# Rework of the kernel's final scatter and layer norm, and a reschedule of the end of the light-only expert job

A Trainium2 kernel in raw Bass, reviewed for correctness before it was run.

## The reference

~~~python
import jax, jax.numpy as jnp
from jax import lax
import numpy as np
D_MODEL = 1024
BATCH = 1
SEQ = 256
DEPTH = 2
GRID_W = 64
CTX_LEN = 256
N_HEADS = 16
QK_NOPE = 64
QK_ROPE = 32
ROPE_FREQS = QK_ROPE // 4
V_HEAD = 64
Q_LORA = 256
KV_LORA = 128
ROPE_THETA = 10000.0
ATTN_DIM = N_HEADS * V_HEAD
SM_SCALE = (QK_NOPE + QK_ROPE) ** -0.5
Q_BLOCK = 128
F_GROUPS = 4
F_GROUP_DIM = 128
FOURIER_DIM = F_GROUPS * F_GROUP_DIM
OFF_KV = Q_LORA
OFF_KR = OFF_KV + KV_LORA
OFF_F = OFF_KR + QK_ROPE
OFF_G = OFF_F + FOURIER_DIM
IN_COLS = OFF_G + 2 * D_MODEL
D_FF = 2816
N_EXPERTS = 8
TOP_K = 2
D_FF_EXPERT = 3584
N_DENSE = (DEPTH + 1) // 2
N_MOE = DEPTH // 2
ALPHA = (2 * DEPTH) ** 0.25
BETA = (8 * DEPTH) ** -0.25
LN_EPS = 1e-6
RMS_EPS = 1e-6
kernel_name = "hybrid_mla_fnet_moe_diffusion_block"
def _layer_norm_f32(x):
    xf = x.astype(jnp.float32)
    mu = jnp.mean(xf, axis=-1, keepdims=True)
    var = jnp.mean(jnp.square(xf - mu), axis=-1, keepdims=True)
    return (xf - mu) * lax.rsqrt(var + LN_EPS)
def ln_affine(x, g, b):
    return (_layer_norm_f32(x) * g + b).astype(x.dtype)
def ln_modulate(x, shift, scale):
    return (_layer_norm_f32(x) * (1.0 + scale) + shift).astype(x.dtype)
def rms_norm(x, g):
    xf = x.astype(jnp.float32)
    y = xf * lax.rsqrt(jnp.mean(jnp.square(xf), axis=-1, keepdims=True) + RMS_EPS)
    return (y * g).astype(x.dtype)
def axial_rope_tables(n_tokens):
    n_rows = n_tokens // GRID_W
    rows = jnp.repeat(jnp.arange(n_rows), GRID_W)
    cols = jnp.tile(jnp.arange(GRID_W), n_rows)
    pos = jnp.stack([rows, cols], axis=-1).astype(jnp.float32)
    inv_freq = 1.0 / (ROPE_THETA ** (jnp.arange(ROPE_FREQS, dtype=jnp.float32) / ROPE_FREQS))
    ang = pos[..., None] * inv_freq
    return jnp.cos(ang), jnp.sin(ang)
def rope_2d(x, cos, sin):
    xs = x.reshape(x.shape[:-1] + (2, 2, ROPE_FREQS))
    x1, x2 = xs[..., 0, :], xs[..., 1, :]
    c, s = cos.astype(x.dtype), sin.astype(x.dtype)
    out = jnp.stack([x1 * c - x2 * s, x2 * c + x1 * s], axis=-2)
    return out.reshape(x.shape)
def mla_queries(proj, g_q, w_uq, rope):
    lead = proj.shape[:-1]
    q = (rms_norm(proj[..., :Q_LORA], g_q) @ w_uq).reshape(lead + (N_HEADS, QK_NOPE + QK_ROPE))
    qn, qr = q[..., :QK_NOPE], q[..., QK_NOPE:]
    if rope is not None:
        cos, sin = rope
        qr = rope_2d(qr, cos[:, None], sin[:, None])
    return qn, qr
def mla_keys(kv_proj, g_kv, w_uk, w_uv, rope):
    lead = kv_proj.shape[:-1]
    ckv = rms_norm(kv_proj[..., :KV_LORA], g_kv)
    kr = kv_proj[..., KV_LORA:]
    kn = (ckv @ w_uk).reshape(lead + (N_HEADS, QK_NOPE))
    v = (ckv @ w_uv).reshape(lead + (N_HEADS, V_HEAD))
    if rope is not None:
        cos, sin = rope
        kr = rope_2d(kr, cos, sin)
    return kn, kr, v
def attend(qn, qr, kn, kr, v):
    s = jnp.einsum('bqhd,bkhd->bhqk', qn, kn) + jnp.einsum('bqhr,bkr->bhqk', qr, kr)
    p = jax.nn.softmax(s.astype(jnp.float32) * SM_SCALE, axis=-1).astype(v.dtype)
    return jnp.einsum('bhqk,bkhd->bqhd', p, v)
def latent_attention(qn, qr, kn_all, kr_all, v_all):
    b, n = qn.shape[:2]
    nb = n // Q_BLOCK
    def to_blocks(t):
        return jnp.moveaxis(t.reshape((b, nb, Q_BLOCK) + t.shape[2:]), 1, 0)
    out = lax.map(lambda qs: attend(qs[0], qs[1], kn_all, kr_all, v_all), (to_blocks(qn), to_blocks(qr)))
    return jnp.moveaxis(out, 0, 1).reshape(b, n, ATTN_DIM)
def fourier_mix(u):
    b, n, _ = u.shape
    ug = u.reshape(b, n, F_GROUPS, F_GROUP_DIM).astype(jnp.float32)
    z = jnp.fft.fft2(ug, axes=(1, 3), norm="ortho")
    return jnp.real(z).astype(u.dtype).reshape(b, n, FOURIER_DIM)
def mixer_out(proj, attn, w_ao, w_fo, w_out):
    four = fourier_mix(proj[..., OFF_F:OFF_G])
    g_a = jax.nn.sigmoid(proj[..., OFF_G:OFF_G + D_MODEL])
    g_f = jax.nn.sigmoid(proj[..., OFF_G + D_MODEL:])
    merged = g_a * (attn @ w_ao) + g_f * (four @ w_fo)
    return merged @ w_out
def swiglu(h, wg, wu, wd):
    return (jax.nn.silu(h @ wg) * (h @ wu)) @ wd
def moe_ffn(h, w_router, b_router, wg, wu, wd):
    shape = h.shape
    t = h.reshape(-1, shape[-1])
    logits = (t @ w_router).astype(jnp.float32) + b_router.astype(jnp.float32)
    top_v, top_i = lax.top_k(logits, TOP_K)
    w = jax.nn.softmax(top_v, axis=-1)
    combine = jnp.sum(jax.nn.one_hot(top_i, N_EXPERTS, dtype=jnp.float32) * w[..., None], axis=1).astype(h.dtype)
    out = jnp.zeros_like(t)
    for e in range(N_EXPERTS):
        out = out + combine[:, e:e + 1] * swiglu(t, wg[e], wu[e], wd[e])
    return out.reshape(shape)
def setup_inputs(seed: int = 0) -> dict:
    key = jax.random.key(seed)
    ks = jax.random.split(key, 32)
    def nrm(k, shape, scale):
        return jax.random.normal(k, shape, jnp.float32) * scale
    D = D_MODEL
    return {
        "x": nrm(ks[0], (BATCH, SEQ, D), 1.0),
        "c": nrm(ks[1], (BATCH, D), 1.0),
        "ctx": nrm(ks[2], (BATCH, CTX_LEN, D), 1.0),
        "c_ctx": nrm(ks[3], (D,), 1.0),
        "w_mod": nrm(ks[4], (DEPTH, D, 6 * D), 0.5 * D ** -0.5),
        "b_mod": nrm(ks[5], (DEPTH, 6 * D), 0.02),
        "w_in": nrm(ks[6], (DEPTH, D, IN_COLS), D ** -0.5),
        "g_q": 1.0 + nrm(ks[7], (DEPTH, Q_LORA), 0.02),
        "w_uq": nrm(ks[8], (DEPTH, Q_LORA, N_HEADS * (QK_NOPE + QK_ROPE)), Q_LORA ** -0.5),
        "g_kv": 1.0 + nrm(ks[9], (DEPTH, KV_LORA), 0.02),
        "w_uk": nrm(ks[10], (DEPTH, KV_LORA, N_HEADS * QK_NOPE), KV_LORA ** -0.5),
        "w_uv": nrm(ks[11], (DEPTH, KV_LORA, N_HEADS * V_HEAD), BETA * KV_LORA ** -0.5),
        "w_ao": nrm(ks[12], (DEPTH, ATTN_DIM, D), ATTN_DIM ** -0.5),
        "w_fo": nrm(ks[13], (DEPTH, FOURIER_DIM, D), BETA * FOURIER_DIM ** -0.5),
        "w_out": nrm(ks[14], (DEPTH, D, D), BETA * D ** -0.5),
        "ln1_g": 1.0 + nrm(ks[15], (DEPTH, D), 0.02),
        "ln1_b": nrm(ks[16], (DEPTH, D), 0.02),
        "ln2_g": 1.0 + nrm(ks[17], (DEPTH, D), 0.02),
        "ln2_b": nrm(ks[18], (DEPTH, D), 0.02),
        "w_ff_gate": nrm(ks[19], (N_DENSE, D, D_FF), D ** -0.5),
        "w_ff_up": nrm(ks[20], (N_DENSE, D, D_FF), BETA * D ** -0.5),
        "w_ff_down": nrm(ks[21], (N_DENSE, D_FF, D), BETA * D_FF ** -0.5),
        "w_router": nrm(ks[22], (N_MOE, D, N_EXPERTS), D ** -0.5),
        "b_router": nrm(ks[23], (N_MOE, N_EXPERTS), 0.01),
        "w_e_gate": nrm(ks[24], (N_MOE, N_EXPERTS, D, D_FF_EXPERT), D ** -0.5),
        "w_e_up": nrm(ks[25], (N_MOE, N_EXPERTS, D, D_FF_EXPERT), BETA * D ** -0.5),
        "w_e_down": nrm(ks[26], (N_MOE, N_EXPERTS, D_FF_EXPERT, D), BETA * D_FF_EXPERT ** -0.5),
    }
def reference(x, c, ctx, c_ctx, w_mod, b_mod, w_in, g_q, w_uq, g_kv, w_uk, w_uv, w_ao, w_fo, w_out,
              ln1_g, ln1_b, ln2_g, ln2_b, w_ff_gate, w_ff_up, w_ff_down,
              w_router, b_router, w_e_gate, w_e_up, w_e_down):
    n_lat = x.shape[1]
    rope = axial_rope_tables(n_lat)
    def channel_mixer(h, l):
        i = l // 2
        if l % 2 == 0:
            return swiglu(h, w_ff_gate[i], w_ff_up[i], w_ff_down[i])
        return moe_ffn(h, w_router[i], b_router[i], w_e_gate[i], w_e_up[i], w_e_down[i])
    for l in range(DEPTH):
        last = l == DEPTH - 1
        mod_x = jnp.split(jax.nn.silu(c) @ w_mod[l] + b_mod[l], 6, axis=-1)
        mod_x = [m[:, None, :] for m in mod_x]
        mod_c = jnp.split(jax.nn.silu(c_ctx) @ w_mod[l] + b_mod[l], 6, axis=-1)
        sh1x, sc1x, gt1x, sh2x, sc2x, gt2x = mod_x
        sh1c, sc1c, gt1c, sh2c, sc2c, gt2c = mod_c
        h_x = ln_modulate(x, sh1x, sc1x)
        h_c = ln_modulate(ctx, sh1c, sc1c)
        proj_x = h_x @ w_in[l]
        qn_x, qr_x = mla_queries(proj_x, g_q[l], w_uq[l], rope)
        kn_x, kr_x, v_x = mla_keys(proj_x[..., OFF_KV:OFF_F], g_kv[l], w_uk[l], w_uv[l], rope)
        if last:
            kv_c = h_c @ w_in[l][:, OFF_KV:OFF_F]
        else:
            proj_c = h_c @ w_in[l]
            kv_c = proj_c[..., OFF_KV:OFF_F]
        kn_c, kr_c, v_c = mla_keys(kv_c, g_kv[l], w_uk[l], w_uv[l], None)
        attn_x = latent_attention(qn_x, qr_x,
                                  jnp.concatenate([kn_c, kn_x], axis=1),
                                  jnp.concatenate([kr_c, kr_x], axis=1),
                                  jnp.concatenate([v_c, v_x], axis=1))
        y_x = mixer_out(proj_x, attn_x, w_ao[l], w_fo[l], w_out[l])
        x = ln_affine(ALPHA * x + gt1x * y_x, ln1_g[l], ln1_b[l])
        if not last:
            qn_c, qr_c = mla_queries(proj_c, g_q[l], w_uq[l], None)
            attn_c = attend(qn_c, qr_c, kn_c, kr_c, v_c).reshape(ctx.shape[0], ctx.shape[1], ATTN_DIM)
            y_c = mixer_out(proj_c, attn_c, w_ao[l], w_fo[l], w_out[l])
            ctx = ln_affine(ALPHA * ctx + gt1c * y_c, ln1_g[l], ln1_b[l])
        f_x = channel_mixer(ln_modulate(x, sh2x, sc2x), l)
        x = ln_affine(ALPHA * x + gt2x * f_x, ln2_g[l], ln2_b[l])
        if not last:
            f_c = channel_mixer(ln_modulate(ctx, sh2c, sc2c), l)
            ctx = ln_affine(ALPHA * ctx + gt2c * f_c, ln2_g[l], ln2_b[l])
    return x
_drawn_inputs = setup_inputs
def setup_inputs(seed=0):
    import zlib
    import numpy as np
    out = dict(_drawn_inputs(seed))
    spreads = {}
    factors = {'ctx': 8.0,
     'c_ctx': 8.0,
     'b_mod': 8.0,
     'g_q': 8.0,
     'w_uq': 8.0,
     'g_kv': 8.0,
     'w_uk': 8.0,
     'w_uv': 6.343,
     'w_ao': 6.248,
     'b_router': 57.254}
    for name, (base, spread) in spreads.items():
        noise = np.random.default_rng([zlib.crc32(name.encode()), seed]).standard_normal(out[name].shape)
        drawn = base * np.exp(spread * noise) if base else spread * noise
        out[name] = __import__('jax').numpy.asarray(drawn.astype(out[name].dtype))
    for name, factor in factors.items():
        out[name] = (out[name] * factor).astype(out[name].dtype)
    return out
~~~

## The kernel before

This version passed the check below.

Parts that the change does not touch are left out, as marked.

~~~python
from contextlib import ExitStack
import numpy as np
import concourse.bass as bass
from concourse import mybir
ALU = mybir.AluOpType
ACT = mybir.ActivationFunctionType
AX = mybir.AxisListType
F32 = mybir.dt.float32
F32R = mybir.dt.float32r
I32 = mybir.dt.int32
U32 = mybir.dt.uint32
P = 128
D = 1024
KD = D // P
SEQ = 256
CTX = 256
NTOK = SEQ + CTX
TT = NTOK // P
DEPTH = 2
HEADS = 16
NOPE = 64
ROPE = 32
QK = NOPE + ROPE
VH = 64
Q_LORA = 256
KV_LORA = 128
FG = 4
FC = 128
HALF = SEQ // 2 + 1
OFF_KV = Q_LORA
OFF_KR = OFF_KV + KV_LORA
OFF_F = OFF_KR + ROPE
OFF_G = OFF_F + FG * FC
HEADS_SIZE = 8 * QK + 4 * NOPE + 4 * VH
D_FF = 2816
FT = D_FF // P
NE = 8
D_FE = 3584
SM_SCALE = float(QK) ** -0.5
ALPHA = float((2 * DEPTH) ** 0.25)
EPS = 1e-6
SLOTS = 4
SLOT = 2048
HIS = 3
SPLIT = ("heads", "ga", "gf", "ao", "fo", "out", "fg", "fu", "fd")
LO_DVE = SLOT * 3 // 4
NFC = D_FE // 512
JOB_CHUNKS = 6 * NFC
E_SLOTS = SLOTS + 2
assert JOB_CHUNKS % E_SLOTS == 0 and JOB_CHUNKS % HIS == 0
SECOND = P // 2
HEAVY = P + SECOND
MID = 2
FEW = {True: {"a": P // 4, "b": P // 4}, MID: {"a": P // 2, "b": P // 4}, False: {"b": P // 2}}
LIGHT = ("a", "b")
MID_SECOND = P // 4
ROWS = {True: (("second", 0, SECOND), ("a", SECOND, P // 4), ("b", SECOND + P // 4, P // 4)),
        MID: (("second", 0, MID_SECOND), ("b", MID_SECOND, P // 4), ("a", SECOND, P // 2)),
        False: (("second", 0, SECOND), ("b", SECOND, P // 2))}
ROW_OF = {two: {c: r0 for c, r0, _ in ROWS[two]} for two in ROWS}
KINDS = ("second", "a", "b")
FIRST_LIGHT = {two: min(ROW_OF[two][c] for c in FEW[two]) for two in ROWS}
NJOB = 2 * NE
NSLOT = 20
C_ID = 0
C_DFTC = C_ID + P
C_DFTT = C_DFTC + 2 * FC
C_COS = C_DFTT + 4 * SEQ
C_SIN = C_COS + NTOK
C_PERM = C_SIN + NTOK
C_SEL = C_PERM + P
C_ONE = C_SEL + 2
C_EPS = C_ONE + 1
C_END = C_EPS + 1
S_C = 0
S_GQ = S_C + 2 * KD
S_GKV = S_GQ + 2 * DEPTH
S_ROUTER = S_GKV + DEPTH
S_BMOD = S_ROUTER + KD * NE
S_END = S_BMOD + DEPTH * 6 * KD
R_IOTA = 0
R_TRI = R_IOTA + P
R_E = R_TRI + P
R_E8 = R_E + NSLOT
R_IOTAH = R_E8 + NJOB
R_IOTAQ = R_IOTAH + P
R_END = R_IOTAQ + P
# ... lines 88 to 95 left out
JOB_ORDER = job_chunks()
CHUNK_OF = {c: n for n, c in enumerate(JOB_ORDER)}
# ... lines 98 to 105 left out
BLOCKS = {True: block_order("aabababab" + "aabbb"), False: block_order("b" * NFC)}
BLOCKS[MID] = BLOCKS[True]
def expert_plan(two):
    after = [[] for _ in range(JOB_CHUNKS)]
    amid = [[] for _ in range(JOB_CHUNKS)]
    def put(t, *steps):
        after[t].extend(steps)
    def light(c, b, gate, up, down):
        put(gate, ("lgate", c, b))
        put(up, ("lup", c, b))
        amid[down].append(("lturn", c, b))
        put(down, ("ldown", c, b))
    put(0, ("gather",))
    put(1, ("outputs",))
    for n in range(4):
        put((4, 7, 8, 9)[n] if two else (3, 4, 6, 7)[n], ("scatter", n))
        put((19, 20, 21, 22)[n] if two else (15, 16, 18, 19)[n], ("next", n))
    put(10 if two else 8, ("turn_sel",))
    put(13 if two else 9, ("slot_w",))
    put(17 if two else 14, ("select",))
    for i, (c, b) in enumerate(BLOCKS[two]):
        if two:
            at = 3 * i + (i < NFC)
            light(c, b, at, at + 1, at + 2)
        else:
            light(c, b, 6 * b + 1, 6 * b + 2, 6 * b + 4)
    for fc in range(NFC):
        up = CHUNK_OF[("up", fc, 0)]
        put(up, ("sig", fc))
        if two:
            put(up + 1, ("sig2", fc))
        put(up + 2, ("act", fc))
    for fc in range(NFC):
        t = 6 * fc + 5 if fc < NFC - 1 else JOB_CHUNKS - 4
        put(t, ("turn", fc))
        if two:
            put(t + 1, ("turn2", fc))
    put(JOB_CHUNKS - (2 if two else 1), ("taken",))
    plan = []
    for t in range(JOB_CHUNKS):
        plan.append(("second", t))
        if t and ("low", t - 1) not in plan:
            plan.append(("low", t - 1))
        plan += amid[t]
        plan.append(("high", t))
        plan += after[t]
    return plan + [("low", JOB_CHUNKS - 1)]
# ... lines 153 to 165 left out
PLANS = {two: expert_plan(two) for two in (True, MID, False)}
CHUNKS = {two: body_chunks(PLANS[two])[0] for two in PLANS}
FREED = {two: body_chunks(PLANS[two])[1] for two in PLANS}
RING_AT = {two: {c: n for n, c in enumerate(CHUNKS[two])} for two in PLANS}
FREED_AT = {two: {c: n for n, c in enumerate(FREED[two])} for two in PLANS}
SHARED = {two: [s for s in PLANS[two] if s[0] in ("gather", "scatter", "turn_sel", "slot_w", "next", "turn") or
                s[0] == "turn2" and two] for two in PLANS}
AHEAD = 2
assert all(CHUNKS[two][n] == ("e", n) for two in PLANS for n in range(AHEAD))
BODY = {two: len(CHUNKS[two]) for two in PLANS}
RING = 9
TURN_SIZES = {True: (9,) * 14, MID: (9,) * 14, False: (9, 8, 8, 9, 8, 8, 9, 8, 8, 9)}
SLOT_OF = {two: [i for size in TURN_SIZES[two] for i in range(size)] for two in PLANS}
LAST_IN = {two: [max(n for n, i in enumerate(SLOT_OF[two]) if i == slot) for slot in range(RING)] for two in PLANS}
assert all(len(SLOT_OF[two]) == BODY[two] for two in PLANS) and BODY[False] == 2 * JOB_CHUNKS
TURNS = {two: 16 * len(TURN_SIZES[two]) for two in PLANS}
TURNS_LAST = {two: 16 * sum(size == RING for size in TURN_SIZES[two]) for two in PLANS}
# ... lines 183 to 238 left out
DOWN = [(0, FT % 4)] + [(f, 4) for f in range(FT % 4, FT, 4)]
assert FT % 4 == 2
DOWN_CHUNKS = [(0, 2, (0, 1))] + [(fg, 4, (dh,)) for fg, _ in DOWN[1:] for dh in range(2)]
DOWN_GROUP = [(g, i == 0 or c[0] != DOWN_CHUNKS[i - 1][0], i + 1 == len(DOWN_CHUNKS) or DOWN_CHUNKS[i + 1][0] != c[0])
              for h in range(2) for i, c in enumerate(DOWN_CHUNKS)
              for g in (h * len(DOWN) + [f for f, _ in DOWN].index(c[0]),)]
DOWN_DONE = [max(c for c, (k, _, _) in enumerate(DOWN_GROUP) if k == g) + 1 for g in range(2 * len(DOWN))]
OUT_HALVES = ((1, 0), (1,))
OUT_CHUNKS = (((0, 0), (0, 1), (1, 0), (1, 1)), ((0, 0), (1, 0), (0, 1), (1, 1)))
IN_ORDER = ((0, 1, 2, 3), (0, 2, 3, 1))
MERGE = [(kind, jj) for kind in ("ga", "gf", "ao", "fo") for jj in range(4)]
GATE_BLOCKS = (4, 5, 10, 11)
EARLY_MOD = (0, 2, 1, 3)
FOURIER_MOD = {1: 4, 4: 5}
MERGE_MOD = ({4: 8, 6: 9, 8: 10, 10: 11}, {})
DENSE_MOD = {(fp, 1): fp - 2 for fp in range(2, 10)}
ATT_MOD = ({48: 6, 51: 7}, {24: 8, 26: 9})
LAST_MOD = {10: (0, (2, 3)), 11: (1, (4, 5))}
HEADS_AT = ((2, 18), (2, 10))
HI_LEFT = ((12, 8, 4), (8, 6, 4))
LO_LEFT = ((9, 5, 1), (5, 3, 1))
# ... lines 260 to 292 left out
def build(nc, w, out):
    ctx = ExitStack()
    with ctx:
        def sem(name):
            return ctx.enter_context(nc.semaphore(name))
        const = ctx.enter_context(nc.sbuf_tensor("const", [P, C_END], F32))
        at_const = nc.sbuf_base - 4 * C_END
        small = ctx.enter_context(nc.sbuf_tensor("small", [P, S_END], F32))
        bmod = ctx.enter_context(nc.sbuf_tensor("bmod", [DEPTH * 12, 512], F32))
        x_res = ctx.enter_context(nc.sbuf_tensor("x_res", [P, TT, D], F32))
        at_x = nc.sbuf_base - 4 * TT * D
        w_hi = ctx.enter_context(nc.sbuf_tensor("w_hi", [P, HIS, SLOT], F32R))
        ring = ctx.enter_context(nc.sbuf_tensor("ring", [P, SLOTS, SLOT], F32))
        h_t = ctx.enter_context(nc.sbuf_tensor("h_t", [P, KD, NTOK], F32))
# ... lines 307 to 309 left out
        reg_q = ctx.enter_context(nc.sbuf_tensor("reg_q", [P, 12288], F32))
        at_q = nc.sbuf_base - 4 * 12288
        reg_v = ctx.enter_context(nc.sbuf_tensor("reg_v", [P, 2048], F32))
        at_v = nc.sbuf_base - 4 * 2048
        reg_a = ctx.enter_context(nc.sbuf_tensor("reg_a", [P, 4096], F32))
        at_a = nc.sbuf_base - 4 * 4096
        reg_f = ctx.enter_context(nc.sbuf_tensor("reg_f", [P, 2048], F32))
        at_f = nc.sbuf_base - 4 * 2048
        lat_kv = ctx.enter_context(nc.sbuf_tensor("lat_kv", [P, NTOK], F32))
        at_lat = nc.sbuf_base - 4 * NTOK
        lat_q = ctx.enter_context(nc.sbuf_tensor("lat_q", [P, 2, NTOK], F32))
        reg_p = ctx.enter_context(nc.sbuf_tensor("reg_p", [P, 3, 512], F32))
        at_p = nc.sbuf_base - 4 * 3 * 512
        reg_r = ctx.enter_context(nc.sbuf_tensor("reg_r", [P, 3, NTOK], F32))
        at_r = nc.sbuf_base - 4 * 3 * NTOK
        gate1 = ctx.enter_context(nc.sbuf_tensor("gate1", [P, 2, D], F32))
        gate2 = ctx.enter_context(nc.sbuf_tensor("gate2", [P, 2, D], F32))
        at_gate2 = nc.sbuf_base - 4 * 2 * D
        c_act = ctx.enter_context(nc.sbuf_tensor("c_act", [P, KD, 32], F32))
        modcol = ctx.enter_context(nc.sbuf_tensor("modcol", [P, DEPTH, 4, KD, 2], F32))
        stat = ctx.enter_context(nc.sbuf_tensor("stat", [P, 80], F32))
# ... lines 331 to 337 left out
        p_last = ctx.enter_context(nc.sbuf_tensor("p_last", [P, 512], F32))
        mod_pm = ctx.enter_context(nc.sbuf_tensor("mod_pm", [P, 2, 512], F32))
        psum = ctx.enter_context(nc.psum_tensor("psum", [P, 8, 512], F32))
# ... lines 341 to 391 left out
        O_PARTS = ((0, 4), (4, 7), (7, 8))
# ... lines 393 to 509 left out
        def landed_by(two, n, turns, turns_last):
            slot = SLOT_OF[two][n]
            before = turns_last if slot == RING - 1 else turns
            return before + (per_slot[slot] + 16 * (turn_in(two, n) + 1))
        def used(two, base, c, kind, fc):
            return base + (n_split + FREED_AT[two][(c, CHUNK_OF[(kind, fc, 1)])] + 1)
        def gathered_at(two, k, bank):
            wide = HEAVY if two else P
            at = k % 2 * wide
            return psum[:, bank, at:at + wide]
        def few_at(two, k, c, n):
# ... lines 521 to 525 left out
            return psum[:, 3 if k < 5 else 7, at:at + n]
        def light_at(two, c, g, wides, twos, total):
            if FEW[two][c] == SECOND:
                return total + g - wides
# ... lines 530 to 548 left out
        mod_done = sem("mod_done")
        dve_own = sem("dve_own")
        act_own = sem("act_own")
        var_ready, std_ready = sem("var_ready"), sem("std_ready")
        xn_ready = sem("xn_ready")
        xn_turned = [sem("xn_turned0"), sem("xn_turned1")]
        ht_act, ht_dve = sem("ht_act"), sem("ht_dve")
        z_scaled = sem("z_scaled")
        x_new = sem("x_new")
        in_mm, in_act, in_dve = sem("in_mm"), sem("in_act"), sem("in_dve")
        rms_mm, rms_act, lat_done = sem("rms_mm"), sem("rms_act"), sem("lat_done")
        kr_perm, kr_sum = sem("kr_perm"), sem("kr_sum")
        kr_done, kr_copied = sem("kr_done"), sem("kr_copied")
        f1_mm, f1_act, f2_mm, f2_dve = sem("f1_mm"), sem("f1_act"), sem("f2_mm"), sem("f2_dve")
        fill_mm, fill_act, fill_dve = sem("fill_mm"), sem("fill_act"), sem("fill_dve")
        rope_cos = sem("rope_cos")
        s_mm, s_max, s_exp, s_rec, s_nrm = sem("s_mm"), sem("s_max"), sem("s_exp"), sem("s_rec"), sem("s_nrm")
        t_mm, t_out = sem("t_mm"), sem("t_out")
        pv_mm, pv_out = sem("pv_mm"), sem("pv_out")
# ... lines 568 to 650 left out
        FIRST_BANK = (0, 2, 6, 0)
        block = ctx.enter_context(nc.Block())
        @block.sync
        def _(sp):
            def load_x(t):
                src = w["ctx"][0] if t < 2 else w["x"][0]
                sp.dma_start(x_res[:, t, :], src[(t % 2) * P:(t % 2 + 1) * P, :]).then_inc(x_in[t], 16)
            sp.dma_start(small[:, :], w["small"]).then_inc(small_in, 16)
            load_x(0)
# ... lines 660 to 663 left out
            def load(n):
                last = n - SLOTS
                if last >= 0 and is_split[last]:
                    sp.wait_ge(w_used, splits_before[last] + 1)
                elif last >= 0:
                    sp.wait_ge(slot_free, last - splits_before[last] + 1)
# ... lines 670 to 675 left out
            for n in range(n_static):
# ... lines 677 to 682 left out
                if n == index_of[("fd", 1, 0, 0)]:
                    sp.wait_ge(x_new, 4)
                    load_ln(1, w["ln2_g"][0], w["ln2_b"][0])
                load(n)
            def expert(e):
                return w["experts"][bass.ds(e, 1)]
            def pair_body(two, g, wides, twos, total):
                base, _, _ = in_body(sp, two, g, twos)
                at = {"e": g, **{c: slot_at(sp.snap(light_at(two, c, g, wides, twos, total))) for c in FEW[two]}}
                src = {}
                for n, (c, i) in enumerate(CHUNKS[two]):
# ... lines 694 to 698 left out
                    if n >= RING:
                        sp.wait_ge(w_used, base + (n_split + FREED_AT[two][CHUNKS[two][before_in(two, n)]] + 1))
                    else:
                        left = min(BODY[k] - FREED_AT[k][CHUNKS[k][LAST_IN[k][slot]]] - 1 for k in PLANS)
                        sp.wait_ge(w_used, base + (n_split - left))
                    sp.dma_start(e_slot[slot], src[c][0, i]).then_inc(landed[slot], 16)
                src = expert(sp.value_load(job_ei[0:1, bass.ds(slot_at(g + 1), 1)], min_val=0, max_val=NE - 1))
                for n in range(AHEAD):
                    sp.wait_ge(w_used, base + (n_split + FREED_AT[two][CHUNKS[two][LAST_IN[two][n]]] + 1))
                    sp.dma_start(e_slot[n], src[0, n]).then_inc(landed[n], 16)
            sp.wait_ge(y_mm, 8 + 4)
            sp.dma_start(route_c, w["route"]).then_inc(route_in, 16)
            sp.dma_start(b_rout, w["b_router"][0].partition_broadcast(P)).then_inc(route_in, 16)
            sp.wait_ge(x_new, norms_before[4])
            sp.wait_ge(mod_sum, mod_at[(1, 11)] + 1)
            load_ln(3, w["ln2_g"][1], w["ln2_b"][1])
            sp.wait_ge(slot_free, n_static - n_split)
            sp.wait_ge(w_used, n_split)
            sp.wait_ge(first_ready, 1)
            src = expert(sp.value_load(e_first[0:1, 0:1], min_val=0, max_val=NE - 1))
            for n in range(AHEAD):
                sp.dma_start(e_slot[n], src[0, n]).then_inc(landed[n], 16)
            twos, ones, total = job_counts(sp)
            wides, mids = heavy_counts(sp)
            with sp.Fori(0, wides) as g:
                pair_body(True, g, wides, twos, total)
            with sp.Fori(0, mids) as i:
                pair_body(MID, sp.snap(i + wides), wides, twos, total)
            with sp.Fori(0, ones) as i:
                pair_body(False, sp.snap(i + twos), wides, twos, total)
            for t in range(2):
                sp.wait_ge(x_new, norms_before[4] + t + 1)
                sp.dma_start(out[0, t * P:(t + 1) * P, :], x_res[:, 2 + t, :]).then_inc(out_done, 16)
            sp.wait_ge(out_done, 32)
        @block.tensor
        def _(pe):
            pending = []
            def mm(o, lhs, rhs, start, stop, sig=None, free=None, **kw):
                ins = pe.matmul(o, lhs, rhs, start=start, stop=stop, **kw)
                if free is not None:
                    pending.append(free)
# ... lines 740 to 757 left out
            def arrived(name):
                n = index_of[name]
                pe.wait_ge(landed[n % SLOTS], arrive[n])
                return n
            def mod_block(b, bank=4):
                l, cb = b
                n = mod_at[b]
# ... lines 765 to 898 left out
            def fourier_and_keys():
                pe.wait_ge(in_act, 3 + 6)
                pe.wait_ge(z_scaled, norms_before[2] + TT)
                first(1, 0)
                first(1, 1)
# ... lines 904 to 1061 left out
            def dense_mixer():
                first = [(0, 0), (0, 1), (1, 0)]
                def gate_up(fp, m, cols, end, between=None):
                    v = split_chunk((("fg", "fu")[m], fp), (KD, 256))
                    for i in range(2):
# ... lines 1067 to 1120 left out
            def router():
# ... lines 1122 to 1133 left out
                mm(psum[:, 3, 0:NE], tri, taken[:, 1, :], start=False, stop=True)
                mm(psum[:, 7, 0:NE], one.to_broadcast([P, P]), taken[:, 0, :], start=True, stop=False)
                mm(psum[:, 7, 0:NE], one.to_broadcast([P, P]), taken[:, 1, :], start=False, stop=True, sig=r_mm)
            def gather(two, p, bank):
                for k in (2 * p, 2 * p + 1):
                    for t in range(2):
                        mm(gathered_at(two, k, bank), xn[:, t, k * P:(k + 1) * P],
                           sel_all[:, t, 0:HEAVY if two else P], start=(t == 0), stop=(t == 1),
                           sig=xg_mm if k % 2 and t == 1 else None)
            def scatter(n, bank):
                t, dh = divmod(n, 2)
                cols = slice(dh * 512, (dh + 1) * 512)
                mm(psum[:, bank, :], sel_few[:, t, :], yc_hi[:, cols], start=True, stop=False)
                mm(psum[:, bank, :], sel_few[:, t, :], yc_lo[:, cols], start=False, stop=False)
                mm(psum[:, bank, :], sel_slot[:, t, :], y_hi[:, cols], start=False, stop=False)
                mm(psum[:, bank, :], sel_slot[:, t, :], y_lo[:, cols], start=False, stop=True, sig=sc_mm)
            def pair_body(two, g, twos, total):
                base, turns, turns_last = in_body(pe, two, g, twos)
                j42, j7 = g * JOB_CHUNKS, g * NFC
                ring = RING_AT[two]
                def arrived_at(c, i):
                    n = ring[(c, i)]
                    pe.wait_ge(landed[SLOT_OF[two][n]], landed_by(two, n, turns, turns_last))
                    return SLOT_OF[two][n]
                def slot_of(t):
# ... lines 1159 to 1221 left out
                def high(t):
                    kind, fc, h = JOB_ORDER[t]
                    if h == 0:
                        if kind == "down":
                            pe.wait_ge(at_ok, j7 + (fc + 1))
                            pe.wait_ge(at_lo_ok, j7 + (fc + 1))
                            if fc == 0:
                                pe.wait_ge(y_dve, 2 * g + 2)
                        elif fc:
                            pe.wait_ge(e_tmp_ok if kind == "gate" else a_ok, j7 + fc)
# ... lines 1232 to 1278 left out
                def read_after(step):
# ... lines 1280 to 1285 left out
                    elif op == "scatter":
                        pe.wait_ge(sc_ok, g * 4 + (step[1] + 1))
                    elif op == "turn_sel":
                        pe.wait_ge(st_ok, g + 2)
# ... lines 1290 to 1300 left out
                for step in PLANS[two]:
# ... lines 1302 to 1311 left out
                    elif op == "gather":
                        pe.wait_ge(l_sel["b"], g + 1)
                        if two:
                            pe.wait_ge(l_sel["a"], g + 1)
                            pe.wait_ge(l_add_ok["b"], j7 + 1)
                        for k in range(KD):
                            for t in range(2):
# ... lines 1319 to 1321 left out
                    elif op == "scatter":
                        n = step[1]
                        if n == 0:
                            pe.wait_ge(y_dve, 2 * g + 2)
                            pe.wait_ge(yc_lo_ok, g + 1)
                            pe.wait_ge(st_ok, g + 1)
# ... lines 1328 to 1344 left out
                    elif op == "lgate":
                        _, c, b = step
                        i = BLOCKS[two].index((c, b))
                        if i:
                            c0, b0 = BLOCKS[two][i - 1]
                            pe.wait_ge(l_add_ok[c0], j7 + (b0 + 1 + (c0 == "b")))
                        else:
                            pe.wait_ge(l_add_ok["b"], j7 + 1)
                        if b == 0:
                            pe.wait_ge(l_x_ok["b"], g + 1)
# ... lines 1355 to 1395 left out
            for l in range(DEPTH):
# ... lines 1397 to 1409 left out
                if l:
                    for cb, (bank, banks) in LAST_MOD.items():
                        mod_block((1, cb), bank)
                        if cb == 11:
                            pe.wait_ge(x_new, norms_before[3] + 2)
                        mod_reduce((1, cb), banks)
                    turn_tiles(2 * l + 1)
# ... lines 1417 to 1429 left out
                pair_body(MID, pe.snap(i + wides), twos, total)
            with pe.Fori(0, ones) as i:
                pair_body(False, pe.snap(i + twos), twos, total)
            pe.wait_ge(st_ok, total + 1)
            pe.wait_ge(yc_ok, 3 * total + 3)
            pe.wait_ge(xg_act, total + 1)
            pe.wait_ge(xg_dve, total + 1)
            pe.wait_ge(yc_lo_ok, total + 1)
            for n in range(4):
                if n < 2:
                    pe.wait_ge(y_dve, 2 * total + n + 1)
                scatter(n, (6, 7, 2, 3)[n])
        @block.scalar
        def _(act):
            own = [0]
            def link(ins):
                own[0] += 1
                ins.then_inc(act_own, 1)
                act.wait_ge(act_own, own[0])
            def mod_copy(b, bank=4):
                n = mod_at[b]
                act.wait_ge(mod_acc, n + 1)
                if n >= 2:
                    act.wait_ge(mod_sum, n - 1)
                act.activation(mod_pm[:, n % 2, :], psum[:, bank, :], ACT.Copy).then_inc(mod_copied, 1)
            def std(n):
                act.wait_ge(var_ready, n + 1)
                act.activation(ln_std[:, n % 4:n % 4 + 1], ln_mv[:, n % 4, 1:2], ACT.Sqrt, bias=eps)\
                   .then_inc(std_ready, 1)
            def split_hi(q):
                n = split_list[q]
                act.wait_ge(landed[n % SLOTS], arrive[n])
                if q >= HIS:
                    act.wait_ge(w_used, q - HIS + 1)
                size = sum(int(np.prod(shape)) for _, shape, _ in chunks[n][1])
                act.activation(w_hi[:, q % HIS, 0:size], ring[:, n % SLOTS, 0:size], ACT.Copy).then_inc(hi_ok, 1)
# ... lines 1466 to 1543 left out
            split_hi(2)
            def latent(l, i, bank):
                if i < 2:
                    dst, gcol, c0 = lat_q[:, i, q0[l]:NTOK], S_GQ + 2 * l + i, q0[l]
                else:
                    dst, gcol, c0 = lat_kv[:, :], S_GKV + l, 0
                act.activation(dst, psum[:, bank, c0:NTOK], ACT.Copy, scale=small[:, gcol:gcol + 1])
                act.activation(squares[:, i, c0:NTOK], psum[:, bank, c0:NTOK], ACT.Square).then_inc(in_act, 1)
            def latent_hi(l, i):
                act.wait_ge(lat_ok, 2 * l + i + 1)
                act.wait_ge(w_used, q_heads[l])
                if i == 0:
                    for k in range(2):
# ... lines 1557 to 1570 left out
            for l in range(DEPTH):
# ... lines 1572 to 1650 left out
                def turned(c):
# ... lines 1652 to 1659 left out
                    if len(tiles) - c in HI_LEFT[l]:
                        act.wait_ge(w_used, q_m)
                        split_hi(q_m + HI_LEFT[l].index(len(tiles) - c))
                for step in plan:
# ... lines 1664 to 1740 left out
                if l == 0:
# ... lines 1742 to 1754 left out
                    def down_hi(g):
                        fg, n = DOWN[g % len(DOWN)]
                        c0 = SEQ if g < len(DOWN) else 0
                        if g >= 2:
                            act.wait_ge(w_used, q_down + DOWN_DONE[g - 2])
                        act.wait_ge(fa_done, fg + n)
                        act.activation(a_hi[:, g % 2, 0:n, :], a_t[:, fg:fg + n, c0:c0 + SEQ], ACT.Copy).then_inc(as_hi, 1)
# ... lines 1762 to 1781 left out
            act.wait_ge(xn_ready, tiles_before[4])
            act.activation(x_res[:, 2:4, :], x_res[:, 2:4, :], ACT.Copy, scale=ALPHA).then_inc(x_scaled, 1)
            act.wait_ge(mod_done, mod_at[(1, 11)] + 1)
            for m in gate_l:
# ... lines 1786 to 1886 left out
        def _(dve):
# ... lines 1888 to 2051 left out
            for l in range(DEPTH):
# ... lines 2053 to 2139 left out
                def inverse(c):
                    dve.wait_ge(s_exp, 64 * l + c + 1)
                    dve.reciprocal(s_inv[:, c % 4:c % 4 + 1], s_sum[:, c % 4:c % 4 + 1]).then_inc(s_rec, 1)
                def values(u):
                    g, pair, s = att[u]
# ... lines 2145 to 2290 left out
            dve.memset(marks[:, 3, :], 1.0)
            dve.memset(need[:, 3:4], 1.0).then_inc(l_add_ok["b"], 1)
            dve.wait_ge(yc_ok, 3)
            dve.tensor_copy(sel_few[:, :, :].rearrange("p t n -> p (t n)"), y_c[:, 0:2 * P])
            dve.tensor_copy(sel_slot[:, :, :].rearrange("p t n -> p (t n)"), y_c[:, 0:2 * P]).then_inc(st_ok, 1)
            for cb, (_, banks) in LAST_MOD.items():
                mod_take((1, cb), banks)
            dve.wait_ge(route_in, 16 + 32)
            dve.tensor_copy(place_j[:, 2, :], e_of_job)
            for t in range(2):
# ... lines 2301 to 2304 left out
                link(dve.tensor_copy(top_if[:, t, :], top_i[:, t, :].bitcast(U32)))
            dve.tensor_tensor(pair_w[:, :, 0], top[:, :, 1], top[:, :, 0], ALU.subtract).then_inc(r_diff, 1)
            for t in range(2):
                for k in range(2):
                    ins = dve.tensor_scalar(hot[:, t, k, :], e_num, top_if[:, t, k:k + 1], None, ALU.is_equal)
            link(ins)
            dve.tensor_tensor(taken[:, :, :], hot[:, :, 0, :], hot[:, :, 1, :], ALU.add).then_inc(r_taken, 1)
            dve.wait_ge(r_exp, 1)
            link(dve.tensor_scalar(pair_w[:, :, 3], pair_w[:, :, 1], 1.0, None, ALU.add))
# ... lines 2314 to 2377 left out
            link(dve.tensor_scalar(job_at[:, 0, :, :], job_at[:, 0, :, :], -1.0, None, ALU.add))
            def take(two, p, bank, i):
                dve.wait_ge(xg_mm, i * 4 + (p + 1))
                for k in (2 * p, 2 * p + 1):
# ... lines 2382 to 2384 left out
            def keep(i):
# ... lines 2386 to 2391 left out
                low(xg_lo[:, half[1], :], xg_next[:, half[1], 0:P], xg_hi[:, half[1], :]).then_inc(xg_dve, 1)
            def add_to_x(n, bank):
                t, dh = divmod(n, 2)
                acc = x_res[:, 2 + t, dh * 512:(dh + 1) * 512]
                dve.tensor_tensor(acc, psum[:, bank, :], acc, ALU.add).then_inc(sc_ok, 1)
            def outputs_lo(base, i):
                dve.wait_ge(w_ok, i + 1)
                dve.wait_ge(yc_hi_ok, i + 1)
                dve.scalar_tensor_tensor(out=yc_lo[:, :], in0=y_c, scalar=w_slot[:, 1:2], in1=yc_hi[:, :].bitcast(F32),
                                         op0=ALU.mult, op1=ALU.subtract).then_inc(yc_lo_ok, 1)
                dve.wait_ge(w_used, base + n_split)
                for dh in range(2):
                    dve.scalar_tensor_tensor(out=psum[:, 4 + dh, :], in0=psum[:, 4 + dh, :], scalar=w_slot[:, 0:1],
                                             in1=gate2[:, 1, dh * 512:(dh + 1) * 512], op0=ALU.mult, op1=ALU.mult)\
                       .then_inc(y_gated, 1)
                for dh in range(2):
                    dve.wait_ge(yhi_ok, 2 * i + (dh + 1))
                    cols = slice(dh * 512, (dh + 1) * 512)
                    low(y_lo[:, cols], psum[:, 4 + dh, :], y_hi[:, cols]).then_inc(y_dve, 1)
            def pair_body(two, g):
                base, _, _ = in_body(dve, two, g, twos)
# ... lines 2413 to 2421 left out
                def light_select(c):
# ... lines 2423 to 2427 left out
                    ins.then_inc(l_sel[c], 1)
                def light_out(c, src, m):
                    wide = D * m // P
                    r0 = ROW_OF[two][c]
# ... lines 2432 to 2435 left out
                    ins.then_inc(yc_ok, 1 if two else 3)
                for c in FEW[two]:
                    light_select(c)
                for i, c in enumerate(KINDS):
                    if c == "second" or c in FEW[two]:
                        n = g + 1 if c == "second" else slot_l[c] + 1
                        ins = dve.tensor_copy(w_tok[:, i, :], job_w[:, :, bass.ds(slot_at(n, NSLOT), 1)]
                                              .rearrange("p t s -> p (t s)"))
                ins.then_inc(w_tok_ok, 1)
                for step in PLANS[two]:
                    op = step[0]
                    if op == "high":
                        split_lo_of(step[1])
                    elif op == "outputs":
                        if two:
                            dve.wait_ge(y_zero, 1)
                        outputs_lo(base, g)
                    elif op == "gather":
                        dve.wait_ge(l_gather_mm, g + 1)
                        for c in FEW[two]:
                            m = FEW[two][c]
                            for k in range(KD):
                                ins = dve.tensor_scalar(x_l[c][:, k, 0:m],
# ... lines 2459 to 2461 left out
                    elif op == "scatter":
                        n = step[1]
                        dve.wait_ge(sc_mm, g * 4 + (n + 1))
                        add_to_x(n, 3)
                    elif op == "turn_sel":
# ... lines 2467 to 2489 left out
                    elif op == "act":
                        fc = step[1]
                        dve.wait_ge(e_tmp_ok, j7 + (fc + 1))
                        dve.wait_ge(w_used, used(two, base, "e", "up", fc))
                        if fc:
                            dve.wait_ge(at_mm, j7 + fc)
# ... lines 2496 to 2503 left out
                        wide = 4 * FEW[two][c]
                        dve.wait_ge(l_sig_ok[c], j7 + (b + 1))
                        dve.tensor_tensor(l_tmp[:, 0:wide], l_sig[:, 0:wide], psum[:, 7, 0:wide], ALU.mult)\
                            .then_inc(l_tmp_ok[c], 1)
                        dve.wait_ge(l_tmp_ok[c], j7 + (b + 1))
                        dve.tensor_tensor(l_a[:, 0:wide], l_tmp[:, 0:wide], psum[:, 7, wide:2 * wide], ALU.mult)\
                            .then_inc(l_a_ok[c], 1)
                    elif op == "ldown":
                        _, c, b = step
                        m = FEW[two][c]
                        cols = D * m // P
                        acc = y_part["a" if m == SECOND else c][:, 0:cols]
                        dve.wait_ge(w_used, used(two, base, c, "down", b))
                        if b == 0:
                            ins = dve.tensor_copy(acc, psum[:, 7, 0:cols])
                        else:
                            ins = dve.tensor_tensor(acc, acc, psum[:, 7, 0:cols], ALU.add)
                        ins.then_inc(l_add_ok[c], 1)
                        if b == NFC - 1:
                            dve.wait_ge(l_add_ok[c], j7 + (NFC + (c == "b")))
                            light_out(c, acc, m)
                    elif op == "next" and step[1] >= 2:
                        if two:
                            dve.wait_ge(x2_ok, g + 1)
                        take(two, step[1], 3, g + 1)
                    elif op == "taken":
                        dve.wait_ge(w_used, used(two, base, "e", "up", NFC - 1))
                        keep(g + 1)
                if two:
                    dve.wait_ge(second_mm, j42 + JOB_CHUNKS)
                    light_out("second", psum[:, 6, :], MID_SECOND if two == MID else SECOND)
            for p in (2, 3):
# ... lines 2536 to 2541 left out
            wides, mids = heavy_counts(dve)
            with dve.Fori(0, wides) as g:
                pair_body(True, g)
            with dve.Fori(0, mids) as i:
                pair_body(MID, dve.snap(i + wides))
            with dve.Fori(0, ones) as i:
                pair_body(False, dve.snap(i + twos))
            outputs_lo(twos * JOB_CHUNKS + total * BODY[False], total)
            dve.wait_ge(ln_in, 32 * 4)
            for n in range(4):
                dve.wait_ge(sc_mm, total * 4 + (n + 1))
                add_to_x(n, (6, 7, 2, 3)[n])
                if n % 2 == 0:
                    continue
                t = n // 2
                dve.wait_ge(sc_ok, total * 4 + (n + 1))
                src, k = x_res[:, 2 + t, :], stats_before[4] + t
                dve.bn_stats(bn[:, 0, :], src[:, 0:512])
                link(dve.bn_stats(bn[:, 1, :], src[:, 512:1024]))
                dve.bn_aggr(ln_mv[:, k % 4, :], bn).then_inc(var_ready, 1)
                dve.wait_ge(var_ready, k + 1)
                dve.scalar_tensor_tensor(out=z_sb[:, t, :], in0=src, scalar=ln_mv[:, k % 4, 0:1], in1=ln_last[0],
                                         op0=ALU.subtract, op1=ALU.mult).then_inc(z_scaled, 1)
                dve.wait_ge(std_ready, k + 1)
                link(dve.reciprocal(ln_rstd[:, k % 4:k % 4 + 1], ln_std[:, k % 4:k % 4 + 1]))
                dve.wait_ge(z_scaled, norms_before[4] + t + 1)
                dve.scalar_tensor_tensor(out=src, in0=z_sb[:, t, :], scalar=ln_rstd[:, k % 4:k % 4 + 1],
                                         in1=ln_last[1], op0=ALU.mult, op1=ALU.add).then_inc(x_new, 1)
        @block.gpsimd
        def _(pool):
            def split_lo(q):
                n = split_list[q]
                pool.wait_ge(hi_ok, q + 1)
                size = sum(int(np.prod(shape)) for _, shape, _ in chunks[n][1])
                a = size * 3 // 4
                pool.tensor_tensor(w_lo[:, n % SLOTS, a:size], ring[:, n % SLOTS, a:size],
                                   w_hi[:, q % HIS, a:size].bitcast(F32), ALU.subtract).then_inc(lo_pool, 1)
            for q in range(4):
                split_lo(q)
# ... lines 2581 to 2621 left out
            def lows(two, g):
                for t in range(JOB_CHUNKS):
                    slot = SLOT_OF[two][RING_AT[two][("e", t)]]
                    pool.wait_ge(hi_ok, g * JOB_CHUNKS + (n_split + t + 1))
                    if two:
                        pool.wait_ge(second_mm, g * JOB_CHUNKS + (t + 1))
                    pool.tensor_tensor(lo_slot[slot][:, LO_DVE:SLOT], e_slot[slot][:, LO_DVE:SLOT],
                                       w_hi[:, (n_split + t) % HIS, LO_DVE:SLOT].bitcast(F32), ALU.subtract)\
# ... lines 2630 to 2634 left out
def constants():
# ... lines 2636 to 2649 left out
    ang = np.tile(np.repeat(ang[:, None], 2, axis=1).reshape(ROPE, SEQ), (4, 1))
# ... lines 2651 to 2676 left out
def query_weights(w_uq):
    v = w_uq.reshape(DEPTH, Q_LORA, 4, 4, QK)
    parts = [v[..., NOPE:].reshape(DEPTH, Q_LORA, 4, -1), v[..., :NOPE].reshape(DEPTH, Q_LORA, 4, -1)]
    return np.ascontiguousarray(np.concatenate(parts, -1).reshape(DEPTH, Q_LORA, -1))
def expert_weights(gate, up, down):
    out = np.empty((NE, JOB_CHUNKS, P, SLOT), np.float32)
    for name, v in (("gate", gate), ("up", up)):
# ... lines 2684 to 2692 left out
_IN_DRAM = ["x", "ctx", "w_mod", "b_mod", "w_in", "w_uk", "w_uv", "w_ao", "w_fo", "w_out", "ln1_g", "ln1_b",
            "ln2_g", "ln2_b", "w_ff_gate", "w_ff_up", "w_ff_down", "b_router"]
def kernel(**inputs):
# ... lines 2696 to 2703 left out
    w = {n: nc.dram_tensor(f"in_{n}", a.shape, F32, kind="ExternalInput").ap() for n, a in arrays.items()}
    out = nc.dram_tensor("out_x", (1, SEQ, D), F32, kind="ExternalOutput").ap()
# ... lines 2706 to 2709 left out
~~~

## The change

The change shortens the serial end of the kernel. In jobs without a second part, the next job's inputs are put in place two chunks earlier, and the last light sum runs after the last low split, so the tensor engine gets its low weights sooner. At the end, each scatter is divided into a light part and a slot part, so the light parts of all four banks run before the slot outputs are ready. For the second token tile the residual is added on the tensor engine by an identity matmul, and the layer norm reads its statistics and values straight from PSUM.

~~~diff
--- before.py
+++ after.py
@@ -122,8 +122,10 @@
         put((19, 20, 21, 22)[n] if two else (15, 16, 18, 19)[n], ("next", n))
     put(10 if two else 8, ("turn_sel",))
     put(13 if two else 9, ("slot_w",))
     put(17 if two else 14, ("select",))
+    if not two:
+        put(JOB_CHUNKS - 3, ("taken",))
     for i, (c, b) in enumerate(BLOCKS[two]):
         if two:
             at = 3 * i + (i < NFC)
             light(c, b, at, at + 1, at + 2)
@@ -139,9 +141,10 @@
         t = 6 * fc + 5 if fc < NFC - 1 else JOB_CHUNKS - 4
         put(t, ("turn", fc))
         if two:
             put(t + 1, ("turn2", fc))
-    put(JOB_CHUNKS - (2 if two else 1), ("taken",))
+    if two:
+        put(JOB_CHUNKS - 2, ("taken",))
     plan = []
     for t in range(JOB_CHUNKS):
         plan.append(("second", t))
         if t and ("low", t - 1) not in plan:
@@ -554,8 +557,9 @@
         xn_turned = [sem("xn_turned0"), sem("xn_turned1")]
         ht_act, ht_dve = sem("ht_act"), sem("ht_dve")
         z_scaled = sem("z_scaled")
         x_new = sem("x_new")
+        out_tile = [sem(f"out_tile{t}") for t in range(2)]
         in_mm, in_act, in_dve = sem("in_mm"), sem("in_act"), sem("in_dve")
         rms_mm, rms_act, lat_done = sem("rms_mm"), sem("rms_act"), sem("lat_done")
         kr_perm, kr_sum = sem("kr_perm"), sem("kr_sum")
         kr_done, kr_copied = sem("kr_done"), sem("kr_copied")
@@ -726,9 +730,9 @@
                 pair_body(MID, sp.snap(i + wides), wides, twos, total)
             with sp.Fori(0, ones) as i:
                 pair_body(False, sp.snap(i + twos), wides, twos, total)
             for t in range(2):
-                sp.wait_ge(x_new, norms_before[4] + t + 1)
+                sp.wait_ge(out_tile[t], 1)
                 sp.dma_start(out[0, t * P:(t + 1) * P, :], x_res[:, 2 + t, :]).then_inc(out_done, 16)
             sp.wait_ge(out_done, 32)
         @block.tensor
         def _(pe):
@@ -1139,15 +1143,22 @@
                     for t in range(2):
                         mm(gathered_at(two, k, bank), xn[:, t, k * P:(k + 1) * P],
                            sel_all[:, t, 0:HEAVY if two else P], start=(t == 0), stop=(t == 1),
                            sig=xg_mm if k % 2 and t == 1 else None)
-            def scatter(n, bank):
+            def scatter_few(n, bank):
                 t, dh = divmod(n, 2)
                 cols = slice(dh * 512, (dh + 1) * 512)
-                mm(psum[:, bank, :], sel_few[:, t, :], yc_hi[:, cols], start=True, stop=False)
-                mm(psum[:, bank, :], sel_few[:, t, :], yc_lo[:, cols], start=False, stop=False)
-                mm(psum[:, bank, :], sel_slot[:, t, :], y_hi[:, cols], start=False, stop=False)
-                mm(psum[:, bank, :], sel_slot[:, t, :], y_lo[:, cols], start=False, stop=True, sig=sc_mm)
+                mm(psum[:, bank, :], sel_few[:, t, :], yc_hi[:, cols], start=True, stop=False, skip_group_check=True)
+                mm(psum[:, bank, :], sel_few[:, t, :], yc_lo[:, cols], start=False, stop=False, skip_group_check=True)
+            def scatter_slots(n, bank):
+                t, dh = divmod(n, 2)
+                cols = slice(dh * 512, (dh + 1) * 512)
+                mm(psum[:, bank, :], sel_slot[:, t, :], y_hi[:, cols], start=False, stop=False, skip_group_check=True)
+                mm(psum[:, bank, :], sel_slot[:, t, :], y_lo[:, cols], start=False, stop=True, sig=sc_mm,
+                   skip_group_check=True)
+            def scatter(n, bank):
+                scatter_few(n, bank)
+                scatter_slots(n, bank)
             def pair_body(two, g, twos, total):
                 base, turns, turns_last = in_body(pe, two, g, twos)
                 j42, j7 = g * JOB_CHUNKS, g * NFC
                 ring = RING_AT[two]
@@ -1435,11 +1446,17 @@
             pe.wait_ge(xg_act, total + 1)
             pe.wait_ge(xg_dve, total + 1)
             pe.wait_ge(yc_lo_ok, total + 1)
             for n in range(4):
-                if n < 2:
-                    pe.wait_ge(y_dve, 2 * total + n + 1)
-                scatter(n, (6, 7, 2, 3)[n])
+                scatter_few(n, (6, 7, 2, 3)[n])
+            for n in range(2):
+                pe.wait_ge(y_dve, 2 * total + n + 1)
+                scatter_slots(n, (6, 7, 2, 3)[n])
+            pe.wait_ge(sc_ok, total * 4)
+            for n in (2, 3):
+                mm(psum[:, n, :], ident, x_res[:, 3, (n - 2) * 512:(n - 1) * 512], start=False, stop=False,
+                   skip_group_check=True)
+                scatter_slots(n, n)
         @block.scalar
         def _(act):
             own = [0]
             def link(ins):
@@ -2441,12 +2458,27 @@
                         n = g + 1 if c == "second" else slot_l[c] + 1
                         ins = dve.tensor_copy(w_tok[:, i, :], job_w[:, :, bass.ds(slot_at(n, NSLOT), 1)]
                                               .rearrange("p t s -> p (t s)"))
                 ins.then_inc(w_tok_ok, 1)
+                def light_sum(c, b):
+                    m = FEW[two][c]
+                    cols = D * m // P
+                    acc = y_part["a" if m == SECOND else c][:, 0:cols]
+                    dve.wait_ge(w_used, used(two, base, c, "down", b))
+                    if b == 0:
+                        ins = dve.tensor_copy(acc, psum[:, 7, 0:cols])
+                    else:
+                        ins = dve.tensor_tensor(acc, acc, psum[:, 7, 0:cols], ALU.add)
+                    ins.then_inc(l_add_ok[c], 1)
+                    if b == NFC - 1:
+                        dve.wait_ge(l_add_ok[c], j7 + (NFC + (c == "b")))
+                        light_out(c, acc, m)
                 for step in PLANS[two]:
                     op = step[0]
                     if op == "high":
                         split_lo_of(step[1])
+                        if not two and step[1] == JOB_CHUNKS - 1:
+                            light_sum("b", NFC - 1)
                     elif op == "outputs":
                         if two:
                             dve.wait_ge(y_zero, 1)
                         outputs_lo(base, g)
@@ -2509,20 +2541,10 @@
                         dve.tensor_tensor(l_a[:, 0:wide], l_tmp[:, 0:wide], psum[:, 7, wide:2 * wide], ALU.mult)\
                             .then_inc(l_a_ok[c], 1)
                     elif op == "ldown":
                         _, c, b = step
-                        m = FEW[two][c]
-                        cols = D * m // P
-                        acc = y_part["a" if m == SECOND else c][:, 0:cols]
-                        dve.wait_ge(w_used, used(two, base, c, "down", b))
-                        if b == 0:
-                            ins = dve.tensor_copy(acc, psum[:, 7, 0:cols])
-                        else:
-                            ins = dve.tensor_tensor(acc, acc, psum[:, 7, 0:cols], ALU.add)
-                        ins.then_inc(l_add_ok[c], 1)
-                        if b == NFC - 1:
-                            dve.wait_ge(l_add_ok[c], j7 + (NFC + (c == "b")))
-                            light_out(c, acc, m)
+                        if two or b < NFC - 1:
+                            light_sum(c, b)
                     elif op == "next" and step[1] >= 2:
                         if two:
                             dve.wait_ge(x2_ok, g + 1)
                         take(two, step[1], 3, g + 1)
@@ -2547,27 +2569,42 @@
             with dve.Fori(0, ones) as i:
                 pair_body(False, dve.snap(i + twos))
             outputs_lo(twos * JOB_CHUNKS + total * BODY[False], total)
             dve.wait_ge(ln_in, 32 * 4)
-            for n in range(4):
+            k = stats_before[4]
+            mean = [ln_mv[:, (k + t) % 4, 0:1] for t in range(2)]
+            rstd = [ln_rstd[:, (k + t) % 4:(k + t) % 4 + 1] for t in range(2)]
+            dev = [ln_std[:, (k + t) % 4:(k + t) % 4 + 1] for t in range(2)]
+            for n in range(2):
                 dve.wait_ge(sc_mm, total * 4 + (n + 1))
-                add_to_x(n, (6, 7, 2, 3)[n])
-                if n % 2 == 0:
-                    continue
-                t = n // 2
+                add_to_x(n, 6 + n)
+            for n in range(2):
                 dve.wait_ge(sc_ok, total * 4 + (n + 1))
-                src, k = x_res[:, 2 + t, :], stats_before[4] + t
-                dve.bn_stats(bn[:, 0, :], src[:, 0:512])
-                link(dve.bn_stats(bn[:, 1, :], src[:, 512:1024]))
-                dve.bn_aggr(ln_mv[:, k % 4, :], bn).then_inc(var_ready, 1)
-                dve.wait_ge(var_ready, k + 1)
-                dve.scalar_tensor_tensor(out=z_sb[:, t, :], in0=src, scalar=ln_mv[:, k % 4, 0:1], in1=ln_last[0],
-                                         op0=ALU.subtract, op1=ALU.mult).then_inc(z_scaled, 1)
-                dve.wait_ge(std_ready, k + 1)
-                link(dve.reciprocal(ln_rstd[:, k % 4:k % 4 + 1], ln_std[:, k % 4:k % 4 + 1]))
-                dve.wait_ge(z_scaled, norms_before[4] + t + 1)
-                dve.scalar_tensor_tensor(out=src, in0=z_sb[:, t, :], scalar=ln_rstd[:, k % 4:k % 4 + 1],
-                                         in1=ln_last[1], op0=ALU.mult, op1=ALU.add).then_inc(x_new, 1)
+                ins = dve.bn_stats(bn[:, n, :], x_res[:, 2, n * 512:(n + 1) * 512])
+            link(ins)
+            dve.bn_aggr(ln_mv[:, k % 4, :], bn).then_inc(var_ready, 1)
+            dve.wait_ge(var_ready, k + 1)
+            dve.scalar_tensor_tensor(out=z_sb[:, 0, :], in0=x_res[:, 2, :], scalar=mean[0], in1=ln_last[0],
+                                     op0=ALU.subtract, op1=ALU.mult).then_inc(z_scaled, 1)
+            dve.wait_ge(std_ready, k + 1)
+            link(dve.reciprocal(rstd[0], dev[0]))
+            dve.wait_ge(z_scaled, norms_before[4] + 1)
+            dve.scalar_tensor_tensor(out=x_res[:, 2, :], in0=z_sb[:, 0, :], scalar=rstd[0], in1=ln_last[1],
+                                     op0=ALU.mult, op1=ALU.add).then_inc(out_tile[0], 1)
+            for n in (2, 3):
+                dve.wait_ge(sc_mm, total * 4 + (n + 1))
+                ins = dve.bn_stats(bn[:, n - 2, :], psum[:, n, :])
+            link(ins)
+            dve.bn_aggr(ln_mv[:, (k + 1) % 4, :], bn).then_inc(var_ready, 1)
+            dve.wait_ge(var_ready, k + 2)
+            dve.scalar_tensor_tensor(out=z_sb[:, 1, :].rearrange("p (b n) -> p b n", b=2), in0=psum[:, 2:4, :],
+                                     scalar=mean[1], in1=ln_last[0].rearrange("p (b n) -> p b n", b=2),
+                                     op0=ALU.subtract, op1=ALU.mult).then_inc(z_scaled, 1)
+            dve.wait_ge(std_ready, k + 2)
+            link(dve.reciprocal(rstd[1], dev[1]))
+            dve.wait_ge(z_scaled, norms_before[4] + 2)
+            dve.scalar_tensor_tensor(out=x_res[:, 3, :], in0=z_sb[:, 1, :], scalar=rstd[1], in1=ln_last[1],
+                                     op0=ALU.mult, op1=ALU.add).then_inc(out_tile[1], 1)
         @block.gpsimd
         def _(pool):
             def split_lo(q):
                 n = split_list[q]
~~~

## The check

The check is the build for the chip, then a run in the instruction-level simulator with its race detector on. The run must end, and the outputs must be finite and agree with the reference within bounds. The ways it can end:

A. it passes
B. a data race: two accesses to the same memory (SBUF, PSUM or DRAM) that nothing orders, a PSUM bank conflict among them
C. a semaphore race: a wait that different increments can meet, or an increment or clear that is not ordered with a wait and can change what the wait sees
D. deadlock or hang: instructions wait on each other for ever, whether the build finds the cycle, the simulator stops, or the run times out
E. NaN or inf turns up in an output or on the way
F. wrong values: finite, but they differ from the reference by more than the check allows
G. a read of memory that was never written or still holds another tile's data, or an access out of bounds
H. the build refuses the kernel: no space, an operand or instruction that the hardware rules do not allow, or a check of the builder such as low-precision accumulation
I. the chip stops the program with an error

## The review, before the run

**Banks of the final scatter (least trusted).** `scatter_few` now starts banks 6, 7, 2 and 3 before any `y_dve` wait, so each bank's last reader must be covered by the waits that remain.
- Bank 6: its reader is `light_out("second", psum[:, 6, :], ...)`. Each job adds 3 to `yc_ok` (1+1+1, or 3 at once) on top of the initial 3, so `yc_ok >= 3*total+3` covers it.
- Bank 7: `light_sum` reads it, and `light_out` follows only after a wait on `l_add_ok`. The same `yc_ok` count covers it.
- Bank 3: the `take` reads precede `keep`, covered by `xg_dve`. `add_to_x` in the body is ordered by `sc_ok`. The last turn, at chunk 38, is covered by the `at_ok` and `at_lo_ok` waits before the last down chunks.
- Bank 2: `yc_lo_ok` at `total + 1` follows the ACT tail's `yc_hi_ok` and comes after the whole DVE body. Dropping `y_dve` therefore exposes no body reader.
- DVE and ACT still work on banks 4 and 5 at this time. The Trainium skill's PSUM page makes collisions a matter of bank and quadrant, and these banks differ.

**Accumulation.** Each bank gets one `start=True` in its first `scatter_few` matmul, and every later matmul has `start=False`. Only that bank's own group starts in it, so under the PSUM page's written-bit rule nothing is cleared in between. `ident` with `x_res[:, 3, ...]` gives the rows unchanged. Bank 2 takes columns 0:512 and bank 3 takes 512:1024, matching `dh`.

**Residual read.** `pe.wait_ge(sc_ok, total * 4)` orders the PE after the last body `add_to_x` on tile 3. The DVE tail adds touch only `x_res[:, 2, :]`. `x_res[:, 3, :]` is overwritten only after `sc_mm` reaches `total*4+4`, which comes after both identity matmuls.

**Tail counts.**
- `sc_mm` rises in order n = 0, 1, 2, 3, and DVE waits in that order.
- `y_dve` at `2*total+1` and `2*total+2` covers columns dh 0 and 1. Slots 2 and 3 follow in program order.
- `var_ready` and `std_ready` go to k+1 and k+2, and `z_scaled` to `norms_before[4]+1` and `+2`, as before.
- `sc_ok` now ends at `total*4+2`. No shown code waits for more.
- SP waits on `out_tile[t]`, which gets exactly one increment, from that tile's last write. No shown waiter needs the two final `x_new` increments.

**Reuse and shapes.** `bn` is rewritten for tile 1 only after `var_ready >= k+1`, so its first `bn_aggr` has finished. `psum[:, 2:4, :]`, the `z_sb` view and the `ln_last` view are all [128, 2, 512]. The instruction has one PSUM tensor input, within the PSUM page's limit. Reading two banks is safe because `sc_mm +4` has been seen.

**"taken" at chunk 39.** `act` and `turn` for fc 6 are at 38, and light steps for b = 6 are at 37, 38 and 40. The DVE branch waits on `used(two, base, "e", "up", NFC - 1)`. That chunk is freed by low 37, which precedes high 38 in the plan. Only the gate and up chunks need the old `xg`, so the overwrite is ordered. The PE needs nothing from "taken" to get there, so no cycle forms.

**Last light sum.** `ldown` for b = 6 is at 40, and DVE handles only high 41 between there and the new place. `split_lo_of(41)` needs high-part work that does not depend on that sum. The next job's bank 7 use waits for `l_sel["b"] >= g + 1`, issued by DVE after the sum has been waited on. The guards `not two` and `two or b < NFC - 1` run the sum exactly once in each kind of job, MID = 2 included.

**Numerics.** The tile 1 sum has the same terms in another order.

**Residual doubt.** Left-out lines hide the definitions of `ident` and `ln_last`, the semaphore total after two additions, the ACT "taken" branch, and whether `matmul` takes `skip_group_check`.

Chances: A 86, B 4, C 1, D 2, E 1, F 2, G 1, H 3, I 0.
Forecast: A.

## The result

The version passed the check. It also gave the right result on a Trainium2 chip.

## Which parts matter

Each of these was run through the same check:

- the change without its part at lines 1439 to 1441 (from `if n < 2:`) of the kernel before: gave wrong values ("output 0 (1, 256, 1024): relative error 8.268e-01 (under 2e-2 is asked for); farthest at (0, 219, 67): 3.6468451023101807 for -8.777109146118164")
- the change without its part at lines 2513 to 2569 (from `m = FEW[two][c]`) of the kernel before: failed with a data race ("RaceCondition: Single-core race (core 0) / WRITE(reg_q) without proper synchronization with prior op READ(reg_q) which is DVE instruction #1490, but this WRITE is only synchronized with DVE instructions through #1489. / Prior Instruction I-23531 : DVE TensorTensor wait:S[l_add_ok_b]>=R[DVE_tmp_23528] out=[dt.float32@reg_q_set+790784:[[12288, 64], [1, 512]]] in=[dt.float32@reg_q_set+7424:[[12288, 64], [1, 512]], dt.float32@reg_q_set+8192:[[12288, 64], [1, 512]]] op=AluOpType.mult ")

## Why

The full version passed with the race detector on. The two partial runs show what two of its parts are needed for.

**Residual of the second tile.** The new DVE tail no longer calls `add_to_x` for n = 2 and 3. It normalises straight from PSUM, with `in0=psum[:, 2:4, :]`, so the residual must already be in banks 2 and 3. The PE puts it there with `mm(psum[:, n, :], ident, x_res[:, 3, (n - 2) * 512:(n - 1) * 512], start=False, ...)`, taking columns 0:512 for bank 2 and 512:1024 for bank 3.

With the old PE tail kept, every scatter still signals `sc_mm`, so the counts still match. That run reached the comparison and failed with relative error 8.268e-01, farthest at row 219. Row 219 is row 91 of the second tile, the one whose residual was then missing.

Three points keep the residual's reads and writes in order:
- `pe.wait_ge(sc_ok, total * 4)` comes before the identity matmuls, after the four body additions of each job.
- The tail's own additions touch only `x_res[:, 2, :]`.
- `x_res[:, 3, :]` is rewritten after `sc_mm` has reached `total*4+4`, so after both identity matmuls.

**The last light sum.** In jobs without a second part, the sum for b = 6 now runs at `if not two and step[1] == JOB_CHUNKS - 1`. The guard `if two or b < NFC - 1` removes it from its old place. With the old `ldown` body kept, both places run it.

That partial run failed with a race. A write to `reg_q` was ordered only after DVE instruction #1489, while #1490 had read it. #1490 is a multiplication over 64 partitions and 512 columns that waits on `l_add_ok_b` and writes from partition 64 (790784 = 64 × 12288 + 4352). That is the shape of `light_out("b", ...)` in such a job.

The second sum writing `acc` behind the first `light_out` fits: the `l_add_ok` wait proves the sum done, not the read after it. The writer is not printed, so this is an inference. The part removed also covered the DVE tail, so the run does not test the tail alone.

With the sum for b = 6 run once, `l_add_ok["b"]` gets 7 increments per job. Those match the waits on `j7 + 1`, with the initial increment. `light_sum` waits on `l_add_ok` before `light_out`, and the next job's `light_select` comes later on the DVE. So `pe.wait_ge(l_sel["b"], g + 1)` still protects bank 7.

**Early light matmuls in the tail.** `scatter_few` opens banks 6, 7, 2 and 3 before the `y_dve` waits. The waits on `yc_ok`, `xg_dve`, `xg_act` and `yc_lo_ok` remain in front of it, and the last two `scatter_slots` reads follow the `y_dve` waits in program order. Each bank has one `start=True`, so no second start discards a partial sum. Removing one of these waits was not run.

**"taken" at chunk 39.** `dve.wait_ge(w_used, used(two, base, "e", "up", NFC - 1))` still guards the overwrite made by `keep`, so the earlier place in the plan does not drop the ordering. Leaving this move out was not run.

**Output.** `out_tile[t]` gets one increment, from the write that finishes tile t, and SP waits for 1.

The evidence does not settle whether any single remaining wait is necessary, and it gives no time saved.

## On a chip

The version gave the right result on a Trainium2 chip, so for that run the question is closed. By the skill's PSUM page, two engines whose accesses overlap in one bank and quadrant can give wrong data, and the overlap depends on timing, so one good run does not cover every timing; the separate banks and the `sc_mm` waits in the code are the argument there.

## The review in hindsight

The forecast was right. The partial runs bear out two of its steps. The review checked that the identity matmul supplies the residual: "Bank 2 takes columns 0:512 and bank 3 takes 512:1024, matching `dh`". Leaving out that part of the PE tail gave wrong values, farthest off in the second tile.

It also checked that the guards "run the sum exactly once in each kind of job, MID = 2 included". With the old `ldown` body kept beside the new call, the sum stood in both places and the detector reported a race on `reg_q`.

The place it trusted least, the banks of the final scatter, was traced reader by reader to a remaining wait. No partial run tests those waits one at a time, so the pass of the full version is what supports that part. No real flaw shows.

## What to carry to other kernels

When an addition moves from one engine to another, check that the new producer and the new consumer change together: with only the consumer changed, every semaphore count here still matched and only the values were wrong. When a step moves to another place in a schedule, check that the old place is switched off for exactly the cases the new place serves. A step that runs twice can overwrite a buffer whose last read nothing has waited for, even on one engine; the skill's VectorE page likewise warns that order on one engine does not make a read after a write safe.
